# A change to a kernel

A Trainium2 kernel in raw Bass. Each change is traced through the code before it is run; then its result is given, and at the end why.

## The inputs

From the reference program:

~~~python
D_MODEL = 1024
BATCH = 1
SEQ = 512
DEPTH = 2
N_A_LAYERS = DEPTH // 2
N_B_LAYERS = DEPTH - N_A_LAYERS
N_HEADS = 16
HEAD_DIM = 64
N_KV_GROUPS = 4
HEADS_PER_GROUP = N_HEADS // N_KV_GROUPS
D_FF = 4 * D_MODEL
CONV_WIDTH = 3
CMP_BLOCK = 32
CMP_STRIDE = 16
SEL_BLOCK = 64
SEL_TOP_N = 16
WINDOW = 512
PHI_HIDDEN = 256
N_BUCKETS = 32
MAX_DISTANCE = 128
Q_BLOCK = 128
EPS = 1e-6
NEG_INF = -1e30
FORCED_SCORE = 1e9
DEPTH_2 = 1
N_META = 16
BLOCK = 128
PAD = BLOCK - N_META
NEG = -1e30
SSD_INNER = 2 * D_MODEL
SSD_HEADDIM = 64
SSD_HEADS = SSD_INNER // SSD_HEADDIM
SSD_GROUPS = 4
SSD_HPG = SSD_HEADS // SSD_GROUPS
SSD_STATE = 128
SSD_CONV = 4
SSD_XBC = SSD_INNER + 2 * SSD_GROUPS * SSD_STATE
ATT_HEADS = 16
ATT_KV_HEADS = 2
ATT_HEADDIM = 64
ATT_GQ = ATT_HEADS // ATT_KV_HEADS
WINDOW_2 = 128
ATT_Q = ATT_HEADS * ATT_HEADDIM
ATT_KV = ATT_KV_HEADS * ATT_HEADDIM
REL_BUCKETS = 32
REL_MAX_DIST = 128
D_FF_2 = 2816
FFN_CONV = 3
N_BRANCH = 2
_drawn_inputs = setup_inputs
def setup_inputs(seed=0):
    out = dict(first_inputs(seed))
    for name, value in second_inputs(seed + 1).items():
        if name != "x":
            out[name + "_2"] = value
    return out
def setup_inputs(seed=0):
    import zlib
    import numpy as np
    out = dict(_drawn_inputs(seed))
    spreads = {}
    factors = {'cmp_pe_k': 23.746,
     'ssd_conv_b_2': 8.0,
     'attn_sinks_2': 8.0,
     'ffn_conv_b_2': 8.0,
     'gate_b_2': 2.68}
    for name, (base, spread) in spreads.items():
        noise = np.random.default_rng([zlib.crc32(name.encode()), seed]).standard_normal(out[name].shape)
        drawn = base * np.exp(spread * noise) if base else spread * noise
        out[name] = __import__('jax').numpy.asarray(drawn.astype(out[name].dtype))
    for name, factor in factors.items():
        out[name] = (out[name] * factor).astype(out[name].dtype)
    return out
~~~

## The kernel

This version passes the check below. Parts that the changes do not touch are left out, as marked.

~~~python
import math
from contextlib import ExitStack, contextmanager
import numpy as np
import concourse.bass as bass
from concourse import mybir
F32 = mybir.dt.float32
F32R = mybir.dt.float32r
ALU = mybir.AluOpType
ACT = mybir.ActivationFunctionType
AX = mybir.AxisListType
P = 128
D = 1024
KT = D // P
SEQ = 512
N_META = 16
TOK = N_META + SEQ
# ... lines 17 to 20 left out
HEADS = 16
DH = 64
GROUPS = 4
HPG = HEADS // GROUPS
N_CMP = 31
CMP_PAD = 32
CMP_STRIDE = 16
CMP_BLOCK = 32
PHI = 256
BUCKETS = 32
REL = BUCKETS + 1
# ... lines 32 to 35 left out
QT = SEQ // P
# ... lines 37 to 39 left out
SSD_HEADS = 32
SSD_GROUPS = 4
SSD_HPG = SSD_HEADS // SSD_GROUPS
# ... lines 43 to 61 left out
REL2 = REL + 1
DT, CS, DECAY, CDEC = range(4)
# ... lines 64 to 71 stand in the diff
U0, T0 = {}, {}
_u, _t = 0, len(TAB_CUTS)
for _name, _n, _m in LAYERS:
    U0[_name], T0[_name] = _u, _t
# ... lines 76 to 79 left out
BAND_CUTS = 4
X_CUTS = 4
MLP_TILES = DFF // P
UCOLS = TILES * P
# ... lines 84 to 96 left out
        self.eng, self.sem, self.n, self.i, self.per, self.start = eng, sem, 0, None, 0, 0
# ... lines 98 to 101 left out
    def mark(self, ins):
        ins.then_inc(self.sem, 1)
        self.n += 1
        return self.at()
    def wait(self, value=None):
        self.eng.wait_ge(self.sem, self.at() if value is None else value)
# ... lines 108 to 116 left out
def program(nc, io):
    ctx = ExitStack()
    with ctx:
        def sb(name, shape, dt=F32, where=ctx):
            return where.enter_context(nc.sbuf_tensor(name, shape, dt))
        def sem(name):
            return ctx.enter_context(nc.semaphore(name))
        X = sb("X", [P, KT, TOK])
        parts = sb("parts", [P, 2, KT, TOK], F32R)
        Hhi, Hlo = parts[:, 0, :, :], parts[:, 1, :, :]
        R = sb("R", [P, TOK])
# ... lines 128 to 132 left out
        whi = sb("whi", [P, 2, UCOLS], F32R)
        wlo = sb("wlo", [P, 2, UCOLS], F32R)
        vecs = sb("vecs", [P, NVEC])
        consts = sb("consts", [P, 3, P])
        ident, ones, causal = consts[:, 0, :], consts[:, 1, :], consts[:, 2, :]
        ps = ctx.enter_context(nc.psum_tensor("ps", [P, 8, 512], F32))
# ... lines 139 to 149 left out
        with ExitStack() as scope:
            mt = sb("mt", [P, 2, SEQ], F32, scope)
            mid = sb("mid", [P, 2, SEQ], F32, scope)
            Mhi = sb("Mhi", [P, KT, SEQ], F32R, scope)
            Mlo = sb("Mlo", [P, KT, SEQ], F32R, scope)
            Nhi = sb("Nhi", [P, KT, TOK], F32R, scope)
            Nlo = sb("Nlo", [P, KT, TOK], F32R, scope)
            acc2 = sb("acc2", [P, TOK], F32, scope)
            sq2 = sb("sq2", [P, 2, TOK], F32, scope)
# ... lines 159 to 165 stand in the diff
            with ExitStack() as part:
                hid = sb("hid", [P, 2, 2, GROUPS, CMP_PAD], F32, part)
# ... lines 168 to 193 stand in the diff
                dts = sb("dts", [P, 2, N_META + P], F32, scope)
                tokh = sb("tokh", [P, 4, NC, SSD_HEADS // 2], F32, scope)
                hv = sb("hv", [P, HV], F32, scope)
                with ExitStack() as part:
                    dtw = sb("dtw", [P, 6, N_META + P], F32, part)
                    al = sb("al", [P, 1], F32, part)
# ... lines 200 to 245 left out
        bands = nc.dram_tensor("bands", [HEADS + HPG, P, SEQ], F32).ap()
# ... lines 247 to 252 left out
        hi_done, lo_done = sem("hi_done"), sem("lo_done")
        mt_full, mt_free = sem("mt_full"), sem("mt_free")
        x_new = sem("x_new")
        h_hi, h_ready = sem("h_hi"), sem("h_ready")
# ... lines 257 to 265 left out
        phi_h, phi_ready = sem("phi_h"), sem("phi_ready")
        dup = [sem(f"dup{n}") for n in range(2)]
        vt_full, vt_free = sem("vt_full"), sem("vt_free")
# ... lines 269 to 275 stand in the diff
        ctr_full, ptc_ready = sem("ctr_full"), sem("ptc_ready")
        s_full = sem("s_full")
# ... lines 278 to 302 left out
        def vec(name, k=0, n=1):
            return vecs[:, VEC[name] + k:VEC[name] + k + n]
        def vec_at(name, k):
            return vecs[:, VEC[name] + k:VEC[name] + k + 1] if isinstance(k, int) else vecs[:, bass.ds(k + VEC[name], 1)]
        def t_at(buf, k, a=0, b=None):
            b = buf.shape[2] if b is None else b
            if isinstance(k, int):
                return buf[:, k, a:b]
            return buf[:, bass.ds(k, 1), a:b].rearrange("p a n -> p (a n)")
        def first(t):
            return P * t * (t + 1) // 2
        def turn_at(t, k):
            bank, at = ((3, 0), (4, 0), (5, 0), (4, 3 * P))[k]
            return bank, at + (t - k) * P
        KEYS_AT = (0, SEQ, 2 * SEQ, SEQ + 3 * P)
        def block_rows(kv, k):
            return kcat[:, kv, :, 1 + 2 * k:1 + 2 * k + CMP_STRIDE * (N_CMP - 1) + 1:CMP_STRIDE]
# ... lines 320 to 323 left out
        def product(par, rows=slice(0, P)):
            return ps[rows, 2 * par:2 * par + 2, 0:HALF]
        def conv_out(r):
# ... lines 327 to 334 left out
        ENTRY = 4
        SUMS = 6
        SUMS2 = ps[:, SUMS:SUMS + 2, 0:HALF]
        R1 = R[:, N_META:TOK]
        @block.sync
        def _(sp):
            sp.dma_start(raw[:, 0, :], io["stream"][0]).then_inc(landed[0], 16)
            for n in range(X_CUTS):
                k = slice(n * KT // X_CUTS, (n + 1) * KT // X_CUTS)
                sp.dma_start(X[:, k, N_META:TOK], io["x"][:, k, :]).then_inc(x_loaded[n], 16)
            sp.dma_start(raw[:, 1, :], io["stream"][1]).then_inc(landed[1], 16)
            sp.dma_start(X[:, :, 0:N_META], io["meta"]).then_inc(meta_loaded, 16)
            with sp.Fori(1, NU // 2) as i:
                for s in range(2):
                    sp.wait_ge(lo_done, i * 2 + (s - 1))
                    src = io["stream"][bass.ds(i * 2 + s, 1), :, :].rearrange("a p n -> p (a n)")
                    sp.dma_start(raw[:, s, :], src).then_inc(landed[s], 16)
            if NU % 2:
                sp.wait_ge(lo_done, NU - 2)
                sp.dma_start(raw[:, 0, :], io["stream"][NU - 1]).then_inc(landed[0], 16)
        @block.gpsimd
        def _(pool):
            def split_low(u, s):
                pool.wait_ge(hi_done, u + 1)
                nc.gpsimd.tensor_tensor(wlo[:, s, :], raw[:, s, :], whi[:, s, :].bitcast(F32),
                                        ALU.subtract).then_inc(lo_done, 1)
            def split_units(a, b):
                if a % 2 and a < b:
                    split_low(a, 1)
                    a += 1
                if b - a > 1:
                    with pool.Fori(0, (b - a) // 2) as i:
                        for s in range(2):
# ... lines 368 to 374 stand in the diff
                    if r % 2 == 0:
                        u = U0["half"] + r // 2 + 1
                        split_low(i * 14 + u, u % 2)
                    gg, c = SCAN_AT.get(r, (0, NC))
                    if c < NC - 2:
# ... lines 380 to 382 left out
                        heads = [P, SSD_HPG, DH]
# ... lines 384 to 389 left out
            nc.gpsimd.tensor_tensor(X[:, :, N_META:], X[:, :, N_META:], R2[:, N_META:].unsqueeze(1).to_broadcast([P, KT, SEQ]), ALU.mult).then_inc(x_scaled, 1)
            split_units(U0["half"] + 33, NU)
        @block.scalar
        def _(act):
# ... lines 394 to 398 left out
            def split_high(s, half):
                act.wait_ge(landed[s], half * 16 + 16)
                nc.scalar.activation(whi[:, s, :], raw[:, s, :], ACT.Copy).then_inc(hi_done, 1)
            def next_unit(layer, c, m=2, turn=0, half_turn=0):
                act.wait_ge(mt_full, turn * m + (T0[layer] + m * (c + 1)))
                u = U0[layer] + c + 2
                split_high(u % 2, half_turn + u // 2)
            def norm_tile(n, part, k, slot, gain, after, a=N_META, hi=Hhi):
                act.wait_ge(*after)
                if gain:
                    nc.scalar.activation(hi[:, k, a:], X[:, k, a:], ACT.Identity, scale=vec(gain, k)).then_inc(h_hi, 1)
                if n or k >= 2:
                    act.wait_ge(sq_add, k + (squares(n) - 1))
                nc.scalar.activation(sq[:, slot, a:], X[:, k, a:], ACT.Square).then_inc(sq_done, 1)
            def entry_tile(k, slot, after):
                act.wait_ge(*after)
                act.wait_ge(sq_add, k + (squares(4) - 1))
                nc.scalar.activation(sq[:, slot, N_META:], X[:, k, N_META:], ACT.Square).then_inc(sq_done, 1)
# ... lines 417 to 467 left out
            def spread(to, at, rows, cols, step=-1, done=band_stored, heads=HEADS):
                act.dma_start(to, bass.AP(scratch.tensor, at, [[TAB, heads], [step, rows], [1, cols]])).then_inc(done, 16)
            def spread_second(c):
# ... lines 471 to 480 left out
                else:
                    act.wait_ge(sink_stored, 48)
                    spread(bands2[:, :, ROW + 1:ROW + ROW0], two + META2 + P - 1, P, N_META)
                    spread(bands0[:, :, 1:], two + OWN2 + N_META - 1, N_META, N_META)
            def spread_first(n):
                heads = HEADS // BAND_CUTS
# ... lines 487 to 500 left out
                normed_unit("conv_out", c, lambda m: norm_tile(1, 1, 2 * c + m, m, "norm_mlp0", (mt_free, T0["conv_out"] + 2 * c + m + 1)), c == 3)
                spread_second(c)
            norm_root(1)
            mlp("mlp0", 2, 2, "kv_norm", spread_first)
            act.dma_start(w2[:, :, :], io["phi_w2"]).then_inc(ctab_loaded, 16)
            def copy_halves(c):
                lows, highs = kcat[0:DH, c, :, 1:SEQ + 1], kcat[DH:P, c, :, 0:SEQ]
                for m in range(2):
                    act.wait_ge(mt_free, T0["kv"] + 2 * c + m + 1)
                    act.dma_start(highs[:, 2 * m, :], lows[:, 2 * m, :]).then_inc(dup[c], 16)
                    act.dma_start(lows[:, 2 * m + 1, :], highs[:, 2 * m + 1, :]).then_inc(dup[c], 16)
# ... lines 512 to 518 stand in the diff
                if c < 2:
                    copy_halves(c)
                if c in (2, 3):
                    phi_parts(c - 2)
                else:
# ... lines 524 to 557 stand in the diff
                        row = Sb[:, r % 2, first(t):first(t + 1)]
                        nc.scalar.activation(row, row, ACT.Exp, bias=nmax[:, r % 2, t:t + 1], scale=-1.0,
                                             accum_out=rsum[:, r % 2, t:t + 1]).then_inc(exp_done, 1)
                    if r % 2:
                        load_near(r % 8 // 2, i * 2 + (r // 8 + 1))
# ... lines 563 to 568 left out
                for r in range(ROUNDS):
# ... lines 570 to 572 left out
                    nc.scalar.activation(PT[:, 0:SEQ], ps[:, 3, :], ACT.Copy).then_inc(pt_act, 1)
# ... lines 574 to 583 left out
            nc.scalar.activation(al[:, :], vec("a_log"), ACT.Exp).then_inc(dt_exp, 1)
            act.wait_ge(dt_abs, 1)
            nc.scalar.activation(dtw[:, 1, :], dtw[:, 1, :], ACT.Exp, scale=-1.0).then_inc(dt_exp, 1)
# ... lines 587 to 591 left out
            with own.loop(2, 10) as i:
                def load_sums(n):
# ... lines 594 to 596 left out
                    act.dma_start(csb[0:w, n % 2, :, 0:w], bass.AP(sums_d.tensor, i * (2 * SSD_HPG * TOK) + at, [[0, w], [TOK, SSD_HPG], [1, w]])).then_inc(cs_loaded[n % 2], 16)
                    for b in range(2):
                        act.dma_start(csf[b * DH:(b + 1) * DH, n % 2, :, 0:w],
                                      bass.AP(sums_d.tensor, i * (2 * SSD_HPG * TOK) + (at + b * TOK), [[0, DH], [2 * TOK, SSD_HPG // 2], [1, w]])).then_inc(cs_loaded[n % 2], 16)
# ... lines 601 to 726 left out
        def _(pe):
            def unit(layer, c, rhs, m_tiles=2, k_tiles=KT, turn=0, turn_m=2, ready=None, free=None):
                s = (U0[layer] + c) % 2
                pe.wait_ge(lo_done, turn + (U0[layer] + c + 1))
                pe.wait_ge(mt_free, turn * turn_m + (T0[layer] + turn_m * c - turn_m) if free is None else free)
                hi, lo = rhs
                for m in range(m_tiles):
                    out = ps[:, 2 * s + m, :]
                    for k in range(k_tiles):
                        if ready and not m:
                            pe.wait_ge(*ready(k))
                        at = slice((k * m_tiles + m) * P, (k * m_tiles + m + 1) * P)
                        for j, (w, x) in enumerate(((whi, hi), (whi, lo), (wlo, hi))):
                            mm = nc.tensor.matmul(out, w[:, s, at], x(k), start=k + j == 0,
                                                  stop=k == k_tiles - 1 and j == 2)
                    mm.then_inc(mt_full, 1)
            def tiles(hi, lo, a=0):
                return (lambda k: hi[:, k, a:]), (lambda k: lo[:, k, a:])
            def norm_sum(n):
                pe.wait_ge(sq_add, squares(n) + KT)
                nc.tensor.matmul(ps[:, SUMS, :], ones, acc[:, N_META:TOK], start=True, stop=True).then_inc(ssum, 1)
            H1, G, M = tiles(Hhi, Hlo, N_META), tiles(Ghi, Glo), tiles(Mhi, Mlo)
# ... lines 749 to 761 left out
            for n, (a, b) in enumerate(TAB_CUTS):
                rows, r = (REL, rel) if b <= TAB1 else (REL2, rel2)
                nc.tensor.matmul(ps[0:HEADS, n, 0:b - a], r[:, :], buckets[0:rows, a:b], start=True, stop=True).then_inc(mt_full, 1)
# ... lines 765 to 767 left out
            with pe.Fori(0, 2) as i:
                for c in range(6):
                    unit("conv_in", c, H1, turn=i * 6, ready=(lambda k: (h_ready, k + 1)) if not c else None,
                         free=None if c else i * 10 + T0["conv_in"])
# ... lines 772 to 774 left out
            for c in range(6):
                unit("kv", c, H1, ready=(lambda k: (h_ready, KT * 2 + k + 1)) if not c else None)
                if not c:
                    norm_sum(2)
                if c in (3, 5):
                    for m in range(2):
                        n = 2 * (c // 2 - 1) + m
                        pe.wait_ge(mt_free, T0["kv"] + 2 * c + m + 1)
                        if n >= 2:
                            pe.wait_ge(vt_free, n - 1)
# ... lines 785 to 804 stand in the diff
            for m in range(2):
                mm = nc.tensor.matmul(ps[:, 4, 0:GROUPS * CMP_PAD], w2[:, m, 0:P], hid[:, 0, m, :, :].rearrange("p g n -> p (g n)"), start=m == 0, stop=m == 1)
            mm.then_inc(cmp_full, 1)
            for g in range(GROUPS):
                for m in range(2):
# ... lines 810 to 842 stand in the diff
                    pe.wait_ge(c_exp, g + 1)
                    for h in range(HPG):
                        mm = nc.tensor.transpose(ps[:, 4, h * P:(h + 1) * P], Sc[:, h * QT:(h + 1) * QT, :].rearrange("p t n -> p (t n)"), ident)
                    mm.then_inc(ctr_full, 1)
                    pe.wait_ge(ptc_ready, g + 1)
                    for h in range(HPG):
                        for t in range(QT):
                            at = (h % 2 * QT + t) * DH
                            mm = nc.tensor.matmul(ps[:, 6 + h // 2, at:at + DH], PTc[:, h, :], vcs[:, t, bass.ds(g * DH, DH)], start=True, stop=True)
                    mm.then_inc(co_full, 1)
                def turn(r):
# ... lines 854 to 856 left out
                    for t in range(QT):
                        pe.wait_ge(exp_done, i * (4 * ROUNDS) + (4 * r + t + 1))
                        for k in range(t + 1):
                            bank, at = turn_at(t, k)
# ... lines 861 to 900 left out
            mlp("mlp1", 4, tiles(Nhi, Nlo, N_META), 3)
            norm_sum(4)
            def norm_sum2(n):
# ... lines 904 to 907 left out
                bank, total = (ENTRY, acc2) if n == 5 else (SUMS, acc)
# ... lines 909 to 911 left out
            def tile2(layer, c, m, rhs, ks=range(KT), k_tiles=KT, m_tiles=2, turn=0, ready=None, free=None, parity=0):
# ... lines 913 to 918 left out
                hi, lo = rhs
# ... lines 920 to 934 left out
                    tile2("half", r // 2, r % 2, rhs, ks, turn=i * 14, ready=ready)
# ... lines 936 to 1006 left out
            for c, (at, w) in enumerate(CHUNKS):
                bank, col = (4, (c - 1) * P) if c else (5, 0)
                mm = nc.tensor.transpose(ps[0:w, bank, col:col + P], GA[:, 0, at:at + w], ident)
            mm.then_inc(v_full, 1)
            with pe.Fori(0, 2) as i:
                for p in range(4):
# ... lines 1013 to 1015 left out
                    def scores(n):
                        if n >= 2:
                            pe.wait_ge(ttr2, base + (n if n == 8 else n - 1))
                        if n == 8:
                            for h in range(2):
                                rows = slice(h * DH, (h + 1) * DH)
# ... lines 1022 to 1107 left out
        def _(dve):
# ... lines 1109 to 1252 left out
            for c in range(4):
                for m in range(2):
                    k = 2 * c + m
                    dve.wait_ge(mt_full, T0["conv_out"] + k + 1)
                    x = X[:, k, N_META:TOK]
                    nc.vector.tensor_tensor(x, x, ps[:, 2 * ((U0["conv_out"] + c) % 2) + m, :], ALU.add).then_inc(mt_free, 1)
# ... lines 1259 to 1264 left out
            for c in range(6):
                for m in range(2):
                    t = T0["kv"] + 2 * c + m + 1
                    out = ps[:, 2 * ((U0["kv"] + c) % 2) + m, :]
                    dve.wait_ge(mt_full, t)
                    if c in (3, 5):
                        if c == 5:
                            dve.wait_ge(vt_full, m + 1)
                        nc.vector.tensor_tensor(Vf[:, m, :], out, R1, ALU.mult).then_inc(mt_free, 1)
                        continue
                    if c >= 2:
                        nc.vector.tensor_tensor(Kf[:, c // 2 - 1, m, :], out, R1, ALU.mult).then_inc(mt_free, 1)
                        continue
                    for half in range(2):
                        rows = slice(half * DH, (half + 1) * DH)
                        to = kcat[rows, c, 2 * m + half, 1 - half:1 - half + SEQ]
                        mul = nc.vector.tensor_tensor(to, out[rows, :], R1[rows, :], ALU.mult)
# ... lines 1282 to 1286 left out
                        nc.vector.tensor_copy(Vt[:, c // 2 - 1, :, m * P:(m + 1) * P], ps[:, 4 + m, :].rearrange("p (t f) -> p t f", t=QT)).then_inc(vt_free, 1)
                if c in (2, 3):
# ... lines 1289 to 1332 stand in the diff
                        own.mark(nc.vector.memset(step[:, :], 0.0))
                    for t in range(QT):
                        bank, at = ((0, 0), (1, 0), (0, P), (2, 0))[t]
                        w = (t + 1) * P
                        nc.vector.tensor_tensor_reduce(Sb[:, r % 2, first(t):first(t) + w], ps[:, bank, at:at + w], near[:, r % 8 // 2, SEQ - w:SEQ],
# ... lines 1338 to 1344 left out
                def turned(r):
                    s = r + 2
                    if s % 2 == 0 and s < ROUNDS:
                        dve.wait_ge(near_loaded[s % 8 // 2], i * 32 + 16 * (s // 8 + 1))
                    dve.wait_ge(pt_full, i * ROUNDS + (r + 1))
                    nc.vector.tensor_copy(PT[:, SEQ:2 * SEQ], ps[:, 4, :]).then_inc(pt_dve, 1)
                    nc.vector.tensor_copy(PT[:, 2 * SEQ:SPAN], ps[:, 5, 0:2 * P]).then_inc(pt_dve, 1)
# ... lines 1352 to 1360 left out
                def compressed_in(gg):
                    if gg == 0:
                        dve.wait_ge(near_loaded[0], i * 32 + 16)
# ... lines 1364 to 1371 left out
                    nc.vector.tensor_tensor(Sc[:, :, :], Sc[:, :, :], cst[:, 0, :].unsqueeze(2).to_broadcast([P, HPG * QT, CMP_PAD]), ALU.subtract).then_inc(c_new, 1)
                def compressed_out(gg):
# ... lines 1374 to 1376 left out
                    nc.vector.tensor_copy(PTc[:, :, :], ps[:, 4, :].rearrange("p (h q) -> p h q", h=HPG)).then_inc(ptc_ready, 1)
# ... lines 1378 to 1388 left out
                    for b in range(2):
                        c = cst[:, 2, b * 2 * QT:(b + 1) * 2 * QT].rearrange("p (h t) -> p h t", h=2).unsqueeze(3).to_broadcast([P, 2, QT, DH])
                        nc.vector.tensor_tensor(O[:, :, 2 * b:2 * b + 2, :].rearrange("p t h d -> p h t d"), ps[:, 6 + b, :].rearrange("p (h t d) -> p h t d", h=2, t=QT),
                                                c, ALU.mult).then_inc(co_done, 1)
                    dve.wait_ge(co_done, i * 4 + 2 * (gg + 1))
                def heads_out(gg):
                    for j in range(2):
                        k = i * 4 + (2 * gg + j)
                        dve.wait_ge(o_full, k + 1)
# ... lines 1398 to 1404 stand in the diff
                for r in range(ROUNDS):
                    coefs(r)
                    turned(r)
# ... lines 1408 to 1415 stand in the diff
                        compressed_out(1)
                heads_out(1)
            for h in range(HPG):
                dve.wait_ge(near_loaded[h], 16 * (GROUPS + 1))
            for c in range(4):
                for m in range(2):
                    k = 2 * c + m
                    dve.wait_ge(mt_full, T0["o"] + k + 1)
                    x = X[:, k, N_META:TOK]
                    nc.vector.tensor_tensor(x, x, ps[:, 2 * ((U0["o"] + c) % 2) + m, :], ALU.add).then_inc(mt_free, 1)
# ... lines 1426 to 1431 left out
            dve.wait_ge(mt_full, T0["dt"] + 1)
            own.mark(nc.vector.tensor_tensor(v[:, 0:N_META], ps[:, 2, 0:N_META], R[:, 0:N_META], ALU.mult))
            for j, (at, w) in enumerate(CHUNKS[1:]):
                rows = slice(j * SSD_HEADS, (j + 1) * SSD_HEADS)
# ... lines 1436 to 1472 left out
            with own.loop(2, 73) as i:
                own.wait()
                own.mark(nc.vector.tensor_scalar(hv[:, :], vecs[:, bass.ds(i * HV + VEC["half"], HV)], one, None, ALU.mult))
                own.wait()
                heads = lambda x, w: x[0:w, :].rearrange("p (h d) -> p h d", h=SSD_HPG)
# ... lines 1478 to 1480 left out
                def convolve(r):
                    dve.wait_ge(mt_free, i * 28 + (T0["half"] + r + 1))
                    to, x = conv_out(r), stg[:, r % 2, :]
# ... lines 1484 to 1490 left out
                def tokens_turned():
                    dve.wait_ge(tok_full, i + 1)
                    half = bass.ds(i * (SSD_HEADS // 2), SSD_HEADS // 2)
# ... lines 1494 to 1553 left out
                def group_variance(gg):
                    dve.wait_ge(gsum, i * 2 + (gg + 1))
                    bank = 4 + 2 * gg
# ... lines 1557 to 1610 left out
            for h in range(KV2):
                rows = slice(h * DH, (h + 1) * DH)
# ... lines 1613 to 1622 left out
            with own.loop(2, 49) as i:
                own.mark(nc.vector.tensor_scalar(Ks2[:, :], t_at(Kd2, i), one, None, ALU.mult))
                nc.vector.tensor_scalar(Vs2[:, :, :], Vt2[:, :, bass.ds(i * DH, DH)], one, None, ALU.mult).then_inc(kv_staged, 1)
                for p in range(4):
# ... lines 1627 to 1636 left out
                    def softmax_out(n):
                        dve.wait_ge(exp2, base + (n + 1 if n < 8 else 10))
                        if n == 8:
                            own.mark(nc.vector.reciprocal(rsum2[0:N_META, 2:4], rsum2[0:N_META, 2:4]))
                            own.wait()
                            scale = rsum2[0:N_META, 2:4].unsqueeze(2).to_broadcast([N_META, 2, ROW0])
# ... lines 1643 to 1677 left out
                    t, gate = product_ready(3 * p + 1)
# ... lines 1679 to 1691 left out
                    t, gate = product_ready(3 * p + 2)
# ... lines 1693 to 1720 left out
            for f, (a, b) in enumerate(((0, FF_CUT), (FF_CUT, FFT))):
                with own.loop((b - a) // 2, 12) as i:
                    for c in range(2):
# ... lines 1724 to 1728 left out
                        for m in (1, 0):
                            taps = [vec_at("fconv", k * 8 + (8 * a + 4 * m + tap)) for tap in range(4)]
                            x, to = Fstg[:, m, :], Fcv[:, m, :]
# ... lines 1732 to 1743 left out
                        up, gate = Fcv[:, 0, :], Fcv[:, 1, :]
# ... lines 1745 to 1749 left out
                for k in range(KT):
                    dve.wait_ge(mt_full, T0[f"ff_out{f}"] + k + 1)
# ... lines 1752 to 1756 left out
            for k in range(KT):
                x = X[:, k, N_META:]
                nc.vector.scalar_tensor_tensor(x, x, vec("final2", k), R1, ALU.mult, ALU.mult).then_inc(out_new, 1)
def tiles_of(a):
    return np.ascontiguousarray(a.reshape(-1, P, a.shape[-1]).transpose(1, 0, 2))
# ... lines 1762 to 1769 left out
def bucket_of(dist):
    d = np.maximum(dist, 0)
    half = BUCKETS // 2
# ... lines 1773 to 1779 left out
def lay_out(a):
    n = {k: np.asarray(v) for k, v in a.items()}
    units = []
    w = n["a_w_in"][0]
    for j in range(4):
        units += columns(w, D + 256 * j, 2 * D + 256 * j, 256 * j)
    units += columns(n["a_w_out"][0], *range(0, D, 256))
    def mlp(layer):
# ... lines 1788 to 1790 left out
            out += columns(w1, *range(c * D, (c + 1) * D, 256))
            out += columns(w2[c * D:(c + 1) * D], *range(0, D, 256))
# ... lines 1793 to 1806 stand in the diff
    z, xs, bm, cm, dt, q, kk, gs, ga = np.cumsum([0, SSD_INNER, SSD_INNER, SSD_GROUPS * STATE, SSD_GROUPS * STATE, SSD_HEADS, D, KV2 * DH * 2, D])
    units.append(padded(tiles_of(np.tile(w[:, dt:q], (1, QT))).reshape(P, -1)))
    w_ssd = n["w_ssd_branch_2"][0]
    for i in range(2):
        for g in (2 * i, 2 * i + 1):
            units += columns(w, (bm + P * g, cm + P * g), xs + 512 * g, xs + 512 * g + 256)
        units += columns(w, *range(z + D * i, z + D * i + D, 256))
        units += columns(w_ssd[D * i:D * i + D], *range(0, D, 256))
# ... lines 1815 to 1843 left out
    half = []
# ... lines 1845 to 1864 left out
    near = [2 * P] * N_META, band, P + N_META - 1 - np.arange(P + N_META - 1), N_META - 1 - np.arange(2 * N_META - 1)
# ... lines 1866 to 1884 left out
~~~

## The check

Each version is built for the chip and then run in the instruction-level simulator with its race detector on. The run must end, and the outputs must be finite and agree with the reference within bounds. A version can fail by a data race, a semaphore race, a deadlock, NaN or inf, wrong values, a read of memory that it has not written, or a refusal by the build. The simulator fills memory that was never written with NaN and refuses most reads of bytes that still belong to an earlier tile.

## Change 1, to the kernel above

~~~diff
--- before.py
+++ after.py
@@ -64,8 +64,8 @@
 TOK_AT = 2
 HV = 2 * 6 * 5 + 2 * KT
 LAYERS = [
-    ("conv_in", 12, 2), ("conv_out", 4, 2), ("mlp0", 32, 2), ("kv", 6, 2), ("phi", 4, 1),
-    ("gate", 1, 1), ("q", 4, 2), ("o", 4, 2), ("mlp1", 32, 2),
+    ("conv_in", 12, 2), ("conv_out", 4, 2), ("mlp0", 32, 2), ("kv", 6, 2), ("gate", 1, 1),
+    ("q", 4, 2), ("phi", 4, 1), ("o", 4, 2), ("mlp1", 32, 2),
     ("dt", 1, 1), ("half", 28, 2), ("kv2", 1, 2), ("pair", 12, 2), ("att", 4, 2), ("out", 4, 2),
     ("ff_in0", FF_CUT, 2), ("ff_out0", KT, 1), ("ff_in1", FFT - FF_CUT, 2), ("ff_out1", KT, 1),
 ]
@@ -159,7 +159,7 @@
         with ExitStack() as scope:
             Kf = sb("Kf", [P, 2, GROUPS // 2, SEQ], F32, scope)
             Vt = sb("Vt", [P, 2, QT, GROUPS * DH], F32, scope)
-            kcmp = sb("kcmp", [P, GROUPS, CMP_PAD], F32, scope)
+            kch = sb("kch", [P, 2, GROUPS, CMP_PAD], F32R, scope)
             vcs = sb("vcs", [P, QT, GROUPS * DH], F32, scope)
             gates = sb("gates", [P, QT, 3 * HEADS], F32, scope)
             ctab = sb("ctab", [P, HEADS, QT * CMP_PAD], F32, scope)
@@ -168,26 +168,26 @@
                 hidv = sb("hidv", [P, 2, GROUPS, QT, CMP_PAD], F32, part)
                 vcmp = sb("vcmp", [P, GROUPS * DH], F32, part)
                 w2 = sb("w2", [P, 2, P + DH], F32, part)
+                Vf = sb("Vf", [P, 2, SEQ], F32, part)
+                phi_k = sb("phi_k", [P, 2, 16, GROUPS * N_CMP], F32R, part)
                 gf = sb("gf", [P, SEQ], F32, part)
-                Vf = sb("Vf", [P, 2, SEQ], F32, part)
-                kcat = sb("kcat", [P, 2, GROUPS, SEQ + 1], F32, part)
-                phi_hi = sb("phi_hi", [P, 2, 16, GROUPS * N_CMP], F32R, part)
-                phi_lo = sb("phi_lo", [P, 2, 16, GROUPS * N_CMP], F32R, part)
+                phi_v = sb("phi_v", [P, 2, 16, GROUPS * N_CMP], F32R, part)
+                with ExitStack() as raw_kv:
+                    kcat = sb("kcat", [P, 2, GROUPS, SEQ + 1], F32, raw_kv)
+                Qall = sb("Qall", [P, KT, SEQ], F32, part)
             Sb = sb("Sb", [P, 2, SPAN], F32, scope)
+            O = sb("O", [P, QT, HPG, DH], F32, scope)
+            near = sb("near", [P, HPG, SEQ], F32, scope)
+            Ks = sb("Ks", [P, 2, 2, 2, SEQ], F32R, scope)
             PT = sb("PT", [P, SPAN], F32, scope)
             Sc = sb("Sc", [P, HPG * QT, CMP_PAD], F32, scope)
             PTc = sb("PTc", [P, HPG, P], F32, scope)
-            near = sb("near", [P, HPG, SEQ], F32, scope)
-            Qall = sb("Qall", [P, KT, SEQ], F32, scope)
-            Qs = sb("Qs", [P, 2, 2, SEQ], F32, scope)
-            Ks = sb("Ks", [P, 2, 2, SEQ], F32, scope)
-            kcs = sb("kcs", [P, 2, CMP_PAD], F32, scope)
-            O = sb("O", [P, QT, HPG, DH], F32, scope)
             nmax = sb("nmax", [P, 2, QT], F32, scope)
             rsum = sb("rsum", [P, 2, QT], F32, scope)
             coef = sb("coef", [P, 2, QT], F32, scope)
             step = sb("step", [P, 1], F32, scope)
             cst = sb("cst", [P, 3, HPG * QT], F32, scope)
+            Qst = sb("Qst", [P, 2, HPG, SEQ], F32R, scope)
         with ExitStack() as rest:
             with ExitStack() as scope:
                 YS = sb("YS", [P, KT, TOK], F32, scope)
@@ -269,7 +269,9 @@
         ctab_loaded, hid_ready = sem("ctab_loaded"), sem("hid_ready")
         cmp_full, cmp_ready = sem("cmp_full"), sem("cmp_ready")
         gate_sig, gate_full, gate_ready = sem("gate_sig"), sem("gate_full"), sem("gate_ready")
-        sink_stored, band_stored, q_staged = sem("sink_stored"), sem("band_stored"), sem("q_staged")
+        sink_stored, band_stored = sem("sink_stored"), sem("band_stored")
+        q_hi, q_lo, k_hi, k_lo = sem("q_hi"), sem("q_lo"), sem("k_hi"), sem("k_lo")
+        q_staged = [sem(f"q_staged{n}") for n in range(2)]
         near_loaded = [sem(f"near_loaded{h}") for h in range(HPG)]
         k_staged = [sem(f"k_staged{n}") for n in range(2)]
         cs_full, c_new, c_exp, co_full, co_done = sem("cs_full"), sem("c_new"), sem("c_exp"), sem("co_full"), sem("co_done")
@@ -368,7 +370,39 @@
                             split_low(i * 2 + (a + s), s)
                 if (b - a) % 2:
                     split_low(b - 1, 0)
-            split_units(0, U0["half"] + 2)
+            def stage_queries(g):
+                pool.wait_ge(q_lo, KT)
+                if g >= 2:
+                    pool.wait_ge(s_full, 8 * (g - 1))
+                for p in range(2):
+                    for b in range(2):
+                        pool.dma_start(Qst[p * DH:(p + 1) * DH, g % 2, b::2, :],
+                                       parts[b * DH:(b + 1) * DH, p, 2 * g:2 * g + 2, N_META:]).then_inc(q_staged[g % 2], 16)
+            def stage_keys(g):
+                if g < 2:
+                    pool.wait_ge(mt_full, T0["phi"] + 2 * (g + 1))
+                    pool.wait_ge(lo_done, U0["o"] + 2 * g)
+                b, other = g % 2, 1 - g % 2
+                rows, to = slice(b * DH, (b + 1) * DH), slice(other * DH, (other + 1) * DH)
+                keys = Kf[rows, :, g // 2, :]
+                nc.gpsimd.tensor_tensor(Ks[rows, b, 0, :, :], keys, ones[rows, 0:1].unsqueeze(2).to_broadcast([DH, 2, SEQ]), ALU.mult).then_inc(k_hi, 1)
+                pool.wait_ge(k_hi, g + 1)
+                pool.dma_start(Ks[to, b, 0, :, :], Ks[rows, b, 0, :, :]).then_inc(k_staged[b], 16)
+                nc.gpsimd.tensor_tensor(Ks[rows, b, 1, :, :], keys, Ks[rows, b, 0, :, :].bitcast(F32), ALU.subtract).then_inc(k_lo, 1)
+                pool.wait_ge(k_lo, g + 1)
+                pool.dma_start(Ks[to, b, 1, :, :], Ks[rows, b, 1, :, :]).then_inc(k_staged[b], 16)
+            split_units(0, U0["phi"] + 2)
+            stage_queries(0)
+            split_units(U0["phi"] + 2, U0["phi"] + 3)
+            stage_queries(1)
+            split_units(U0["phi"] + 3, U0["phi"] + 4)
+            stage_keys(0)
+            split_units(U0["o"], U0["o"] + 2)
+            stage_keys(1)
+            for g in (2, 3):
+                stage_queries(g)
+                stage_keys(g)
+            split_units(U0["o"] + 2, U0["half"] + 2)
             nc.gpsimd.memset(YS[:, :, :], 0.0).then_inc(ys_zero, 1)
             with pool.Fori(0, 2) as i:
                 for r in range(1, 29):
@@ -512,7 +546,7 @@
             def phi_parts(kv):
                 act.wait_ge(dup[kv], 64)
                 for k in range(16):
-                    nc.scalar.activation(phi_hi[:, kv, k, :].rearrange("p (g n) -> p g n", g=GROUPS), block_rows(kv, k),
+                    nc.scalar.activation((phi_k, phi_v)[kv][:, 0, k, :].rearrange("p (g n) -> p g n", g=GROUPS), block_rows(kv, k),
                                          ACT.Identity, bias=vec(("pe_k", "pe_v")[kv], k)).then_inc(phi_h, 1)
             for c in range(6):
                 next_unit("kv", c)
@@ -524,34 +558,33 @@
                     a = c - 2 * (c > 3)
                     for a in (2 * a, 2 * a + 1):
                         spread_compressed(a)
+            for k in range(KT):
+                nc.scalar.activation(Hhi[:, k, N_META:TOK], X[:, k, N_META:TOK], ACT.Identity,
+                                     scale=vec("norm_mix1", k)).then_inc(h_hi, 1)
+            next_unit("gate", 0, m=1)
+            act.wait_ge(mt_free, T0["gate"] + 1)
+            nc.scalar.activation(gf[0:3 * HEADS, :], gf[0:3 * HEADS, :], ACT.Sigmoid).then_inc(gate_sig, 1)
+            for c in range(4):
+                next_unit("q", c)
+            for k in range(KT):
+                act.wait_ge(mt_free, T0["q"] + k + 1)
+                nc.scalar.activation(Hhi[:, k, N_META:TOK], Qall[:, k, :], ACT.Copy).then_inc(q_hi, 1)
+            def load_near(h, g):
+                act.dma_start(near[:, h, :], bands[bass.ds(g * HPG + h, 1), :, :].rearrange("a p n -> p (a n)")
+                              if not isinstance(g, int) else bands[g * HPG + h]).then_inc(near_loaded[h], 16)
             for c in range(4):
                 next_unit("phi", c, m=1)
-                for k in range(KT if c == 1 else 0):
-                    nc.scalar.activation(Hhi[:, k, N_META:TOK], X[:, k, N_META:TOK], ACT.Identity,
-                                         scale=vec("norm_mix1", k)).then_inc(h_hi, 1)
                 act.wait_ge(mt_free, T0["phi"] + c + 1)
                 h = hid[:, c // 2, c % 2, :, 0:N_CMP]
                 if c < 2:
                     nc.scalar.activation(h, h, ACT.Silu).then_inc(hid_ready, 1)
                 for t in range(QT if c >= 2 else 0):
                     nc.scalar.activation(hidv[:, c % 2, :, t, 0:N_CMP], h, ACT.Silu).then_inc(hid_ready, 1)
-            next_unit("gate", 0, m=1)
-            act.wait_ge(mt_free, T0["gate"] + 1)
-            nc.scalar.activation(gf[0:3 * HEADS, :], gf[0:3 * HEADS, :], ACT.Sigmoid).then_inc(gate_sig, 1)
-            for c in range(4):
-                next_unit("q", c)
-            def load_near(h, g):
-                act.dma_start(near[:, h, :], bands[bass.ds(g * HPG + h, 1), :, :].rearrange("a p n -> p (a n)")
-                              if not isinstance(g, int) else bands[g * HPG + h]).then_inc(near_loaded[h], 16)
-            act.wait_ge(band_stored, 16 * (5 + BAND_CUTS))
-            for h in range(HPG):
-                load_near(h, 0)
-            act.wait_ge(mt_free, T0["kv"] + 12)
+                if c == 1:
+                    act.wait_ge(band_stored, 16 * (5 + BAND_CUTS))
+                    for n in range(HPG):
+                        load_near(n, 0)
             with act.Fori(0, 2) as i:
-                for gg in range(2):
-                    for rows in (slice(0, DH), slice(DH, P)):
-                        keys = Kf[gg * DH:(gg + 1) * DH, :, bass.ds(i, 1), :].rearrange("p b a n -> p (b a) n")
-                        act.dma_start(Ks[rows, gg, :, :], keys).then_inc(k_staged[gg], 16)
                 def exps(r):
                     for t in range(QT):
                         act.wait_ge(ttr_done, i * (4 * ROUNDS) + (4 * r + t + 1))
@@ -785,20 +818,27 @@
                         for t in range(QT):
                             mm = nc.tensor.transpose(ps[:, 4 + m, t * P:(t + 1) * P], Vf[:, m, t * P:(t + 1) * P], ident)
                         mm.then_inc(vt_full, 1)
+            unit("gate", 0, H1, m_tiles=1, turn_m=1, ready=lambda k: (h_ready, KT * 3 + k + 1), free=T0["gate"] - 2)
+            for c in range(4):
+                unit("q", c, H1, free=None if c > 1 else (T0["gate"], T0["q"])[c])
+                if c == 0:
+                    pe.wait_ge(gate_sig, 1)
+                    for t in range(QT):
+                        mm = nc.tensor.transpose(ps[:, 7, t * 3 * HEADS:(t + 1) * 3 * HEADS], gf[0:3 * HEADS, t * P:(t + 1) * P], ident[0:3 * HEADS, 0:3 * HEADS])
+                    mm.then_inc(gate_full, 1)
             for c in range(4):
                 u = U0["phi"] + c
                 pe.wait_ge(lo_done, u + 1)
                 pe.wait_ge(mt_free, T0["phi"] + (c - 1 if c else -2))
                 s, kv = u % 2, c // 2
+                x = (phi_k, phi_v)[kv]
+                pe.wait_ge(phi_ready, 16 * (kv + 1))
                 for k in range(16):
-                    if c % 2 == 0:
-                        pe.wait_ge(phi_ready, 16 * kv + k + 1)
                     at = slice(k * P, (k + 1) * P)
-                    for j, (w, x) in enumerate(((whi, phi_hi), (whi, phi_lo), (wlo, phi_hi))):
-                        mm = nc.tensor.matmul(ps[:, 2 * s, 0:GROUPS * N_CMP], w[:, s, at], x[:, kv, k, :],
+                    for j, (w, part) in enumerate(((whi, 0), (whi, 1), (wlo, 0))):
+                        mm = nc.tensor.matmul(ps[:, 2 * s, 0:GROUPS * N_CMP], w[:, s, at], x[:, part, k, :],
                                               start=k + j == 0, stop=k == 15 and j == 2)
                 mm.then_inc(mt_full, 1)
-            unit("gate", 0, H1, m_tiles=1, turn_m=1, ready=lambda k: (h_ready, KT * 3 + k + 1))
             pe.wait_ge(ctab_loaded, 16 + 16 * QT * P // CMP_STRIDE)
             pe.wait_ge(hid_ready, 2 + 2 * QT)
             pe.wait_ge(vt_free, 4)
@@ -810,33 +850,30 @@
                     blocks = hidv[:, m, g, :, :].rearrange("p t n -> p (t n)")
                     mm = nc.tensor.matmul(ps[:, 5, g * DH:(g + 1) * DH], blocks, w2[:, m, P:P + DH], start=m == 0, stop=m == 1)
             mm.then_inc(cmp_full, 1)
-            pe.wait_ge(gate_sig, 1)
-            for t in range(QT):
-                mm = nc.tensor.transpose(ps[:, 7, t * 3 * HEADS:(t + 1) * 3 * HEADS], gf[0:3 * HEADS, t * P:(t + 1) * P], ident[0:3 * HEADS, 0:3 * HEADS])
-            mm.then_inc(gate_full, 1)
-            for c in range(4):
-                unit("q", c, H1, free=None if c > 1 else T0["q"])
             pe.wait_ge(gate_ready, 1)
             pe.wait_ge(cmp_ready, 2)
             with pe.Fori(0, 2) as i:
-                heads = [(h // 2, h % 2 * DH) for h in range(HPG)]
                 def scores(r):
-                    gg, (j, a) = r // 8, heads[r % 8 // 2]
+                    gg, h = r // 8, r % 8 // 2
                     if r % 8 == 0:
-                        pe.wait_ge(q_staged, i * 2 + (gg + 1))
+                        pe.wait_ge(q_staged[gg], i * 64 + 64)
                         pe.wait_ge(k_staged[gg], i * 32 + 32)
+                        pe.wait_ge(k_lo, i * 2 + (gg + 1))
                     if r:
                         pe.wait_ge(ttr_done, i * (4 * ROUNDS) + 4 * r)
                     for t in range(QT):
                         bank, at = ((0, 0), (1, 0), (0, P), (2, 0))[t]
-                        mm = nc.tensor.matmul(ps[:, bank, at:at + (t + 1) * P], Qs[a:a + DH, gg, j, t * P:(t + 1) * P],
-                                              Ks[a:a + DH, gg, r % 2, 0:(t + 1) * P], start=True, stop=True)
+                        for part in range(2):
+                            mm = nc.tensor.matmul(ps[:, bank, at:at + (t + 1) * P], Qst[:, gg, h, t * P:(t + 1) * P],
+                                                  Ks[:, gg, part, r % 2, 0:(t + 1) * P], start=part == 0, stop=part == 1)
                     mm.then_inc(s_full, 1)
                 def compressed_scores(gg):
-                    for h, (j, a) in enumerate(heads):
+                    for h in range(HPG):
                         for t in range(QT):
-                            at = (j * QT + t) * CMP_PAD
-                            mm = nc.tensor.matmul(ps[:, 3 + h % 2, at:at + CMP_PAD], Qs[a:a + DH, gg, j, t * P:(t + 1) * P], kcs[a:a + DH, gg, :], start=True, stop=True)
+                            at = (h // 2 * QT + t) * CMP_PAD
+                            for part in range(2):
+                                keys = kch[:, part, bass.ds(i * 2 + gg, 1), :].rearrange("p a n -> p (a n)")
+                                mm = nc.tensor.matmul(ps[:, 3 + h % 2, at:at + CMP_PAD], Qst[:, gg, h, t * P:(t + 1) * P], keys, start=part == 0, stop=part == 1)
                     mm.then_inc(cs_full, 1)
                 def compressed(gg):
                     g = i * 2 + gg
@@ -1289,44 +1326,46 @@
                     kv = c - 2
                     for k in range(16):
                         dve.wait_ge(phi_h, 16 * kv + k + 1)
-                        hi, lo = (x[:, kv, k, :].rearrange("p (g n) -> p g n", g=GROUPS) for x in (phi_hi, phi_lo))
+                        hi, lo = ((phi_k, phi_v)[kv][:, part, k, :].rearrange("p (g n) -> p g n", g=GROUPS) for part in range(2))
                         nc.vector.scalar_tensor_tensor(lo, block_rows(kv, k), vec(("pe_k", "pe_v")[kv], k), hi.bitcast(F32),
                                                        ALU.add, ALU.subtract).then_inc(phi_ready, 1)
+            for k in range(KT):
+                dve.wait_ge(h_hi, KT * 3 + k + 1)
+                nc.vector.scalar_tensor_tensor(Hlo[:, k, N_META:TOK], X[:, k, N_META:TOK], vec("norm_mix1", k),
+                                               Hhi[:, k, N_META:TOK].bitcast(F32), ALU.mult, ALU.subtract).then_inc(h_ready, 1)
+            dve.wait_ge(mt_full, T0["gate"] + 1)
+            nc.vector.tensor_tensor(gf[0:3 * HEADS, :], ps[0:3 * HEADS, 2 * (U0["gate"] % 2), :], R1[0:3 * HEADS, :], ALU.mult).then_inc(mt_free, 1)
+            for k in range(KT):
+                dve.wait_ge(mt_full, T0["q"] + k + 1)
+                out = ps[:, 2 * ((U0["q"] + k // 2) % 2) + k % 2, :]
+                nc.vector.scalar_tensor_tensor(Qall[:, k, :], out, DH ** -0.5, R1, ALU.mult, ALU.mult).then_inc(mt_free, 1)
+            dve.wait_ge(gate_full, 1)
+            own.mark(nc.vector.tensor_copy(gates[:, :, :], ps[:, 7, 0:QT * 3 * HEADS].rearrange("p (t c) -> p t c", t=QT)))
+            own.wait()
+            seen = gates[:, 0, 0:3 * HEADS:3]
+            nc.vector.tensor_scalar(seen, seen, vec("has_any"), None, ALU.mult).then_inc(gate_ready, 1)
+            dve.wait_ge(gate_ready, 1)
+            for k in range(KT):
+                dve.wait_ge(q_hi, k + 1)
+                nc.vector.tensor_tensor(Hlo[:, k, N_META:TOK], Qall[:, k, :], Hhi[:, k, N_META:TOK].bitcast(F32), ALU.subtract).then_inc(q_lo, 1)
+            one = ones[:, 0:1]
             for c in range(4):
                 dve.wait_ge(mt_full, T0["phi"] + c + 1)
                 nc.vector.tensor_copy(hid[:, c // 2, c % 2, :, 0:N_CMP],
                                       ps[:, 2 * ((U0["phi"] + c) % 2), 0:GROUPS * N_CMP].rearrange("p (g n) -> p g n", g=GROUPS)).then_inc(mt_free, 1)
-                for k in range(KT if c == 1 else 0):
-                    dve.wait_ge(h_hi, KT * 3 + k + 1)
-                    nc.vector.scalar_tensor_tensor(Hlo[:, k, N_META:TOK], X[:, k, N_META:TOK], vec("norm_mix1", k),
-                                                   Hhi[:, k, N_META:TOK].bitcast(F32), ALU.mult, ALU.subtract).then_inc(h_ready, 1)
-            dve.wait_ge(mt_full, T0["gate"] + 1)
-            nc.vector.tensor_tensor(gf[0:3 * HEADS, :], ps[0:3 * HEADS, 2 * (U0["gate"] % 2), :], R1[0:3 * HEADS, :], ALU.mult).then_inc(mt_free, 1)
             dve.wait_ge(cmp_full, 1)
-            nc.vector.tensor_copy(kcmp[:, :, :], ps[:, 4, 0:GROUPS * CMP_PAD].rearrange("p (g n) -> p g n", g=GROUPS)).then_inc(cmp_ready, 1)
+            keys = ps[:, 4, 0:GROUPS * CMP_PAD].rearrange("p (g n) -> p g n", g=GROUPS)
+            own.mark(nc.vector.tensor_scalar(kch[:, 0, :, :], keys, one, None, ALU.mult))
+            own.wait()
+            nc.vector.tensor_tensor(kch[:, 1, :, :], keys, kch[:, 0, :, :].bitcast(F32), ALU.subtract).then_inc(cmp_ready, 1)
             dve.wait_ge(cmp_full, 2)
             own.mark(nc.vector.tensor_copy(vcmp[:, :], ps[:, 5, 0:GROUPS * DH]))
             own.wait()
             for t in range(QT):
                 copy = nc.vector.tensor_scalar(vcs[:, t, :], vcmp[:, :], vec("quarter", t), None, ALU.mult)
             copy.then_inc(cmp_ready, 1)
-            dve.wait_ge(gate_full, 1)
-            own.mark(nc.vector.tensor_copy(gates[:, :, :], ps[:, 7, 0:QT * 3 * HEADS].rearrange("p (t c) -> p t c", t=QT)))
-            own.wait()
-            seen = gates[:, 0, 0:3 * HEADS:3]
-            nc.vector.tensor_scalar(seen, seen, vec("has_any"), None, ALU.mult).then_inc(gate_ready, 1)
-            dve.wait_ge(gate_ready, 1)
             dve.wait_ge(ctab_loaded, 16 + 16 * QT * P // CMP_STRIDE)
-            for k in range(KT):
-                dve.wait_ge(mt_full, T0["q"] + k + 1)
-                out = ps[:, 2 * ((U0["q"] + k // 2) % 2) + k % 2, :]
-                nc.vector.scalar_tensor_tensor(Qall[:, k, :], out, DH ** -0.5, R1, ALU.mult, ALU.mult).then_inc(mt_free, 1)
-            dve.wait_ge(mt_free, T0["q"] + KT)
-            one = ones[:, 0:1]
             with own.loop(2, 66) as i:
-                def stage(gg):
-                    nc.vector.tensor_scalar(Qs[:, gg, :, :], Qall[:, bass.ds(i * 4 + 2 * gg, 2), :], one, None, ALU.mult)
-                    nc.vector.tensor_scalar(kcs[:, gg, :], t_at(kcmp, i * 2 + gg), one, None, ALU.mult).then_inc(q_staged, 1)
                 def scores(r):
                     if r >= 2:
                         dve.wait_ge(s_full, i * ROUNDS + (r + 1))
@@ -1398,7 +1437,6 @@
                         own.mark(nc.vector.tensor_scalar(t_at(Hhi, k, N_META), ps[:, 6 + j, :], one, None, ALU.mult))
                         own.wait()
                         nc.vector.tensor_tensor(t_at(Hlo, k, N_META), ps[:, 6 + j, :], t_at(Hhi, k, N_META).bitcast(F32), ALU.subtract).then_inc(o_ready, 1)
-                stage(0)
                 compressed_in(0)
                 scores(0)
                 compressed_out(0)
@@ -1408,8 +1446,6 @@
                     if r + 2 < ROUNDS:
                         scores(r + 2)
                     weighted(r)
-                    if r == 4:
-                        stage(1)
                     if r == 7:
                         compressed_in(1)
                         heads_out(0)
@@ -1793,14 +1829,14 @@
         return out
     units += mlp(0)
     units += columns(n["w_kv"], *range(0, 6 * GROUPS * DH, 256))
-    for w in ("phi_k_w1", "phi_v_w1"):
-        for m in range(PHI // P):
-            units.append(tiles_of(n[w][:, m * P:(m + 1) * P]).reshape(P, -1))
     w, wo = n["b_w_qg"][0], n["b_w_o"][0]
     tail = np.zeros((D, P), np.float32)
     tail[:, :3 * HEADS] = w[:, HEADS * DH:]
     units.append(padded(tiles_of(tail).reshape(P, -1)))
     units += columns(w, *range(0, D, 256))
+    for name in ("phi_k_w1", "phi_v_w1"):
+        for m in range(PHI // P):
+            units.append(tiles_of(n[name][:, m * P:(m + 1) * P]).reshape(P, -1))
     units += columns(wo, *range(0, D, 256))
     units += mlp(1)
     w = n["w_in_2"][0]
~~~

### Trace

1. The hunks, in order.
- LAYERS: gate and q now precede phi; U0 and T0 move for gate, q and phi.
- Buffers: kcmp becomes kch (F32R, hi/lo); phi_hi/phi_lo become phi_k/phi_v; kcat sits in a nested stack and Qall follows in its bytes; Qs and kcs go; Ks doubles; Qst is new; the overlay order changes.
- Semaphores: q_hi, q_lo, k_hi, k_lo and two q_staged.
- Pool: stage_queries and stage_keys between weight splits.
- ACT: phi parts, norm_mix1 tiles, gate, q, q_hi, phi, near loads; the Ks DMAs go.
- PE: gate, q and gate transposes before phi; scores over 128 rows in two parts.
- DVE: the same order, q_lo, kch; stage() goes.
- lay_out: the phi weight units follow q.

2. Unit numbers: kv 48..53, gate 54, q 55..58, phi 59..62, o 63. For tiles, T0 gate = kv+12, q = gate+1, phi = q+8, o = phi+4. lay_out emits kv, gate, 4 q, 4 phi, wo, which matches. Units from o onward keep their numbers.

3. Are the PSUM slots free? Gate is s=0, bank 0; the last s=0 unit is kv c=4, freed at kv+10 = `T0["gate"] - 2`. q c=0 has s=1 and waits T0 gate, so kv c=5 is freed. q c=1 has s=0 and waits T0 q, so gate is freed. q c=2 waits T0q+2. phi c=0 is unit 59, s=1, and waits T0phi-2 = q+6, so q c=2 is drained; c=1 waits T0phi, c=2 waits +1, c=3 waits +2. o c=0, s=1, waits T0o-2, which covers phi c=2. DVE reads gate from bank 0 and phi from `2 * ((U0["phi"] + c) % 2)`. All agree.

4. ACT refills: `next_unit("kv", 5)` splits 55, gate splits 56 after mt_full gate+1, q splits 57..60, phi splits 61..64. Each slot's preceding unit is finished by the quoted mt_full wait.
Pool: split_units(0,61) ends with 60 in slot 0; (61,62) takes the odd branch; (62,63) does slot 0; (63,65) does 63 and 64; (65,102) does 65 and then 36 units. Nothing is skipped or repeated.

5. Can Pool block the others? stage_queries(0) waits q_lo 8. That needs all q drained, gate_full and q_hi; units 59 and 60 are already split and none of these needs 61. ACT issues q_hi before its phi refills. stage_keys(0) waits mt_full phi+2, units 59 and 60. stage_keys(1) waits phi+4; units 61 and 62 are split by then. Its `lo_done, U0["o"] + 2` is 65, reached by the split just before it. stage_queries(2) waits s_full 8 and (3) waits 16, reached from groups 0 and 1 alone. Unit 65 is first needed after the attention loop. No cycle.

6. Overlay offsets from the start of `part`, in bytes. Old occupants: hid 0-2048, hidv -6144, vcmp -7168, w2 -8704, Vf -12800, phi_k -28672, gf -30720, phi_v -46592, kcat -63008, Qall 46592-62976. New occupants (SPAN 1280): Sb 0-10240, O -14336, near -22528, Ks -38912, PT -44032, Sc -46080, PTc -48128, small ones to about 48420, Qst to about 64804.

7. near lies wholly in phi_k. ACT loads it at c == 1 after `act.wait_ge(mt_free, T0["phi"] + c + 1)`, so both phi_k units have been read. Ks[:,0] is 22528-30720: phi_k and gf. stage_keys(0) waits phi+2, and the gf transposes precede phi on PE, where matmuls complete in order according to the Trainium skill's TensorE page. Ks[:,1] is exactly phi_v's first 8192 bytes and waits phi+4. Ks[:,0] ends on gf's boundary.

8. Does Qst overwrite live Qall? Its bytes lie over Qall. Qall's readers are the ACT copies (q_hi) and the DVE subtracts (q_lo); DVE waits each q_hi, and Pool waits `q_lo, KT`. Closed. Qall over kcat: DVE waited all 32 phi_h, its own kcat reads precede the norm_mix1 h_ready that PE needs for gate and q, and the dup DMAs were awaited by ACT.

9. Does Hhi get overwritten under the PE? norm_mix1 tiles follow next_unit("kv",5), mt_full kv+12. Query copies follow next_unit("q",3), mt_full q+8, so every matmul reading H1 is done. Hlo is behind q_hi. DVE's readback of Qall is ordered through mt_free, ACT and q_hi. Later heads_out writes tiles 2g, 2g+1, the very tiles group g's Qst came from; PE waited q_staged before the scores leading to o_full. Group 2 reads tiles 4 and 5, untouched in trip 0.

10. Staging counts: four query DMAs give 64 per group and PE waits `i * 64 + 64`; two key DMAs give 32 and PE waits `i * 32 + 32`; k_lo waits 1..4. The next fill of a slot comes after s_full, which follows PE's waits, so no later DMA can fill an earlier full count. For g=2, s_full 8 means rounds 0..7 were read from slot 0; for g=3, 16 covers slot 1. The body order of compressed_scores against scores is left out; DVE's compressed_in(0) precedes round 0 and compressed_in(1) comes at r == 7, consistent with reads before 8 and 16.

11. Values: Qst rows 0-63 are query hi, 64-127 query lo; `b::2` with tiles 2g, 2g+1 gives h = 2j+b, the old mapping. Ks holds the same keys in both halves, hi then lo, so two matmuls give (qhi+qlo)(khi+klo). kch uses 128 rows, as kcs was read at both a=0 and a=64. For g=1, rows 64-127 are the source and 0-63 the copy, the old gg*DH half. The two parts are adjacent per region, so each start clears bits only after the previous group closed.

12. Legality: the Pool operands are all SBUF on one partition range. Could a DMA into float32r be refused as a cast? The DMA page of the Trainium skill says float32r destinations always cast and casting is SWDGE only; these are `pool.dma_start`, so legal. kch's low part reads one PSUM tensor and one SBUF tensor, with own.wait between. k_hi and k_lo are awaited before each DMA reads its source.

13. Removed waits: ACT's mt_free kv+12 guarded Kf; Pool now has q_lo, issued after those DVE writes. Losing stage() changes no own.mark, so 66 stands. The ctab wait remains before the loop. kch lo and vcs reach PE through cmp_ready 2. The phi wait 16*(kv+1) equals all low parts.

14. Space: kch adds 512; the phase tail goes from about 65060 to 64804, so growth is about 256 bytes. The full total cannot be formed because allocations are left out.

15. No fault is found. The riskiest new access is the Qst DMA over Qall, closed by `pool.wait_ge(q_lo, KT)`; next is Ks over phi_k, gf and phi_v, closed by the mt_full wait. The forecast is a pass, with residual doubt on omitted lines.

Verdict before the run: it passes the check (chance of passing: 84 in 100).

### Result

The version passed the check.

## Why change 1 passed

A near version failed with a data race:

~~~text
RaceCondition: Single-core race (core 0)
WRITE(Qst) without proper synchronization with prior op READ(Qall) which is DVE instruction #365, but this WRITE is only synchronized with DVE instructions through #364. The current op is SDMA packets on SWDGE queue 0 (qPoolDynamic) engines 0,1,2,3,4,5,6,7,8,9,10,11,12,13,14,15 (#1 on engine 0).
Prior Instruction I-13867 : DVE TensorTensor wait:S[q_hi]>=5 out=[dt.float32r@parts_set+6352:[[8448, 128], [1, 512]]] in=[dt.float32@Qall_set+2048:[[4096, 128], [1, 512]], dt.float32@parts_set+2128:[[8448, 128], [1, 512]]] op=AluOpType.subtract  update:S[q_lo]++1
[cut]
~~~

From that version to this one:

~~~diff
--- before.py
+++ after.py
@@ -372,5 +372,5 @@
                     split_low(b - 1, 0)
             def stage_queries(g):
-                pool.wait_ge(q_lo, 4 if g == 0 else KT)
+                pool.wait_ge(q_lo, KT)
                 if g >= 2:
                     pool.wait_ge(s_full, 8 * (g - 1))
@@ -382,4 +382,5 @@
                 if g < 2:
                     pool.wait_ge(mt_full, T0["phi"] + 2 * (g + 1))
+                    pool.wait_ge(lo_done, U0["o"] + 2 * g)
                 b, other = g % 2, 1 - g % 2
                 rows, to = slice(b * DH, (b + 1) * DH), slice(other * DH, (other + 1) * DH)
~~~

The most fragile place is the new overlay. By printed shapes, counted from the start of `part`, `Qall` holds bytes 46592 to 62976 and `Qst` about 48420 to 64804. Group 0's slot, about 48420 to 56612, lies over parts of tiles 0 to 4 of `Qall`, although its DMAs read only tiles 0 and 1 of `parts`.

The last readers of `Qall` are the ACT copies counted by `q_hi` and the DVE subtracts counted by `q_lo`. Each subtract first waits its `q_hi`, so `pool.wait_ge(q_lo, KT)` covers all eight tiles on both engines before any query DMA.

The near version waited 4 for group 0. Its message names the DMA write of `Qst` against the DVE subtract waiting `S[q_hi]>=5` and reading `Qall_set+2048`. That is element 2048, tile 4, the fifth subtract; a wait of 4 reaches only instruction #364. The rule comes from the message: a write must be ordered after prior reads of the same bytes.

The other differing line, `pool.wait_ge(lo_done, U0["o"] + 2 * g)`, is not in that message; its effect alone is not run.

On a chip. No chip run of this version is shown, and a pass in the simulator leaves that open.

The trace in hindsight. The forecast was right. Step 8 decided it, naming the same `Qst` over `Qall` overlap and `q_lo` wait that the near version's message confirms. Step 3 is false where it says "o c=0, s=1, waits T0o-2, which covers phi c=2": `T0["o"] - 2` is T0phi+2, while phi c=2 is drained at T0phi+3. That drain is closed instead by `pe.wait_ge(cmp_ready, 2)`, which DVE meets only after all four phi copies. Step 10 leaned on left-out loop order and step 14 on a total that cannot be formed; the pass settles the first for the simulator only. Step 5 treated the `lo_done` wait only as a possible deadlock, and what it protects was not examined.

To carry over. When a DMA fills a buffer laid over an older one, compute which old tiles its bytes cover and wait for every reader of them, not only for the producers of the tiles the DMA reads.
